# A change to a kernel

A Trainium2 kernel in raw Bass. Each change is traced through the code before it is run; then its result is given, and at the end why.

## The inputs

From the reference program:

~~~python
D_MODEL = 1024
BATCH = 1
SEQ = 1024
DEPTH = 2
GRID_W = 64
CTX_LEN = 256
HEAD_DIM = 64
ROPE_THETA = 10000.0
NORM_EPS = 1e-6
Q_BLOCK = 128
A_HEADS = 4
A_KV_HEADS = 2
B_HEADS = 4
B_QK_DIM = 32
B_V_DIM = 2 * B_QK_DIM
C_HEADS = 8
C_HEAD = 64
C_WIDTH = C_HEADS * C_HEAD
C_DECAY_LORA = 64
C_ICL_LORA = 64
C_GATE_LORA = 128
N_DIR = 2
C_GN_EPS = 64e-5
A_Q = A_HEADS * HEAD_DIM
A_KV = A_KV_HEADS * HEAD_DIM
B_Q = B_HEADS * 2 * B_QK_DIM
B_V = B_HEADS * B_V_DIM
C_SLICE = 3 * C_WIDTH + N_DIR * C_DECAY_LORA + N_DIR * C_ICL_LORA + C_GATE_LORA
IN_SPLITS = (A_Q, A_Q + A_KV, A_Q + 2 * A_KV, A_Q + 2 * A_KV + B_Q, A_Q + 2 * A_KV + 2 * B_Q, A_Q + 2 * A_KV + 2 * B_Q + B_V)
IN_WIDTH = A_Q + 2 * A_KV + 2 * B_Q + B_V + C_SLICE
MIX_WIDTH = A_HEADS * HEAD_DIM + B_HEADS * B_V_DIM + C_WIDTH
N_GROUPS = 4
EXPERTS_PER_GROUP = 8
N_EXPERTS = N_GROUPS * EXPERTS_PER_GROUP
TOP_K = 2
EXPERT_FF = 512
EXPERT_BLOCK = 128
~~~

The reference program's inputs, by name, type and shape:

~~~text
x: float32 [1, 1024, 1024]
c: float32 [1, 1024]
ctx: float32 [1, 256, 1024]
c_ctx: float32 [1024]
w_mod: float32 [2, 1024, 6144]
b_mod: float32 [2, 6144]
g_mix: float32 [2, 1024]
g_ffn: float32 [2, 1024]
w_in: float32 [2, 1024, 3200]
a_q_gain: float32 [2, 64]
a_k_gain: float32 [2, 64]
b_lq1: float32 [2, 32]
b_lk1: float32 [2, 32]
b_lq2: float32 [2, 32]
b_lk2: float32 [2, 32]
b_subln: float32 [2, 64]
c_mu: float32 [2, 1920]
c_w0: float32 [2, 2, 512]
c_w2: float32 [2, 2, 64, 512]
c_a0: float32 [2, 2, 512]
c_a2: float32 [2, 2, 64, 512]
c_g2: float32 [2, 128, 512]
c_k_k: float32 [2, 512]
c_k_a: float32 [2, 512]
c_r_k: float32 [2, 8, 64]
c_ln_w: float32 [2, 512]
c_ln_b: float32 [2, 512]
w_out: float32 [2, 1024, 1024]
r_w_group: float32 [2, 1024, 4]
r_b_group: float32 [2, 4]
r_w_expert: float32 [2, 1024, 32]
r_b_expert: float32 [2, 32]
e_w1: float32 [2, 32, 1024, 512]
e_w3: float32 [2, 32, 1024, 512]
e_w2: float32 [2, 32, 512, 1024]
g_final: float32 [1024]
~~~

## The kernel

This version passes the check below. Parts that the changes do not touch are left out, as marked.

~~~python
from contextlib import ExitStack, contextmanager
import numpy as np
import concourse.bass as bass
from concourse import mybir
F32 = mybir.dt.float32
I32 = mybir.dt.int32
U32 = mybir.dt.uint32
ALU = mybir.AluOpType
ACT = mybir.ActivationFunctionType
AX = mybir.AxisListType
ds = bass.ds
P = 128
D = 1024
DT = D // P
DEPTH = 2
# ... lines 16 to 18 left out
NT = TOK // P
CT = CTX // P
# ... lines 21 to 26 left out
CW = 512
# ... lines 28 to 50 left out
C = 64
# ... lines 52 to 63 left out
def phase(nc, carried=()):
    sems = list(carried)
    with ExitStack() as ctx:
        def sb(name, shape, dt=F32):
            return ctx.enter_context(nc.sbuf_tensor(nc_name(name), shape, dt))
        def sem(name):
            s = nc.alloc_semaphore(nc_name(name))
            sems.append(s)
            return s
# ... lines 73 to 93 left out
    cb, sb = table(32)
# ... lines 95 to 98 left out
    before = [i[:, None] < i[None, :], i[:, None] > i[None, :]]
# ... lines 100 to 120 left out
class Net:
    def __init__(self, nc, ins, out):
        self.ins = ins
        self.out = out
        self.table = {}
        self.x = nc.dram_tensor("s_x", [TOK, D], F32).ap()
        self.mod = nc.dram_tensor("s_mod", [DEPTH, 2, 6 * D], F32).ap()
        self.hT = nc.dram_tensor("s_hT", [NT, P, D], F32).ap()
        self.qkT = nc.dram_tensor("s_qkT", [A_Q + A_KV + 2 * B_Q, TOK], F32).ap()
        self.v = nc.dram_tensor("s_v", [TOK, A_KV + B_V], F32).ap()
        self.y = nc.dram_tensor("s_y", [TOK, D], F32).ap()
        self.scan = nc.dram_tensor("s_scan", [TOK, 9 * CW], F32).ap()
        self.gb = nc.dram_tensor("s_gb", [TOK, 2 * CW], F32).ap()
# ... lines 134 to 200 stand in the diff
QK_W = A_Q + A_KV + 2 * B_Q
QB = QK_W // P
V_W = A_KV + B_V
CHUNK = 480
C_CHUNKS = [(n, CHUNK) for n in range(0, CS, CHUNK)]
A_CHUNKS = [(n, min(CHUNK, ATT - n)) for n in range(0, ATT, CHUNK)]
def heads_of(ap, n=CH):
    return ap.rearrange("p (h d) -> p h d", d=HD)
def input_projection_phase(nc, net, ps, layer):
    ins = net.ins
    LAST = 2 * NT
    SHIFTED = ((0, 112), (112, P - 1))
    with phase(nc) as (sb, sem):
# ... lines 214 to 216 left out
        G, S = sb("G", [P, D]), sb("S", [P, D])
        if FUSE:
            GA, ya, yb = sb("GA", [P, D]), sb("ya", [P, D]), sb("yb", [P, D])
        ga_in, y_in, x_sum, x_st = (sem(n) for n in ("ga_in", "y_in", "x_sum", "x_st"))
        x, h = sb("x", [P, D]), sb("h", [P, D])
# ... lines 222 to 246 left out
        w_in = [sem(f"w_in{c}") for c in range(len(C_CHUNKS))]
# ... lines 248 to 254 left out
        w_ps, a_ps, g_ps, w_added, a_added, g_done, sig_done, l_done = (
            sem(n) for n in ("w_ps", "a_ps", "g_ps", "w_added", "a_added", "g_done", "sig_done", "l_done"))
        ss_done, kroot_done, kka_done, rr_done, kd_done, kd_sum_done, rks_done, bonus_done = (
            sem(n) for n in ("ss_done", "kroot_done", "kka_done", "rr_done", "kd_done", "kd_sum_done", "rks_done",
                             "bonus_done"))
        rv_st, outs_st, gb_st = [sem(f"rv_st{b}") for b in range(2)], sem("outs_st"), sem("gb_st")
        rope_in, v_st = [sem(f"rope_in{b}") for b in range(2)], [sem(f"v_st{b}") for b in range(3)]
        qmean_done, qroot_done, qa_done, b_step, qb_done, qk_ps, qk_done = (
            sem(n) for n in ("qmean_done", "qroot_done", "qa_done", "b_step", "qb_done", "qk_ps", "qk_done"))
        qk_st = [sem(f"qk_st{b}") for b in range(2)]
        no_r = sem("no_r")
        bc = lambda name: ins[name][layer].partition_broadcast(P)
# ... lines 267 to 272 stand in the diff
            return C_CHUNKS if i < NT else A_CHUNKS
        def runs(i, c):
            c0, n = chunks(i)[c]
            if layer < DEPTH - 1 or i % NT >= CT:
                return [(c0, c0 + n)]
            wanted = [(CW, CS)] if i < NT else [(A_Q, A_Q + 2 * A_KV), (A_Q + 2 * A_KV + B_Q, ATT)]
            return [(max(a, c0), min(b, c0 + n)) for a, b in wanted if a < c0 + n and b > c0]
        def chunks_through(i, c):
            return (sum(bool(runs(t, k)) for t in range(i) for k in range(len(chunks(t))))
                    + sum(bool(runs(i, k)) for k in range(c + 1)))
        def chunks_before(i):
# ... lines 284 to 286 left out
        with nc.Block() as block:
            @block.sync
            def _(sp):
# ... lines 290 to 296 left out
                def load_mod(j):
                    m = net.mod[layer][j]
                    if FUSE:
                        at = net.mod[layer - 1][j][5 * D:6 * D]
                        sp.dma_start(GA[:], at.partition_broadcast(P)).then_inc(ga_in, 16)
                    sp.dma_start(G[:], m[D:2 * D].partition_broadcast(P)).then_inc(g_in[j], 16)
                    sp.dma_start(S[:], m[0:D].partition_broadcast(P)).then_inc(g_in[j], 16)
                def load_w(src, c, at, n):
                    cols = ins["w_in"][layer].rearrange("(t p) n -> p t n", p=P)[:, :, at + src:at + src + n]
                    sp.dma_start(w[:, c, :, 0:n], cols).then_inc(w_in[c], 16)
# ... lines 307 to 312 left out
                consts = [(mu, bc("c_mu")), (w2, ins["c_w2"][layer].rearrange("z r c -> (z r) c")),
                          (a2, ins["c_a2"][layer].rearrange("z r c -> (z r) c")), (g2, ins["c_g2"][layer]),
                          (w0, bc("c_w0")), (a0, bc("c_a0")), (kk_g, bc("c_k_k")), (ka_g, bc("c_k_a")),
                          (rk_g, ins["c_r_k"][layer].rearrange("h d -> (h d)").partition_broadcast(P))]
# ... lines 317 to 374 left out
                for i in range(-1, LAST + 2):
# ... lines 376 to 403 left out
                    if i == -1:
                        for buf, src in consts:
                            sp.dma_start(buf[:], src).then_inc(c_in, 16)
                        for at, n, name in ((0, 4, "a_q_gain"), (4, 2, "a_k_gain")):
                            rep = bc(name).unsqueeze(1).broadcast_to([P, n, HD])
                            sp.dma_start(gains[:, at:at + n, :], rep).then_inc(gains_in, 16)
# ... lines 410 to 419 left out
            def _(pool):
                def gather(t):
                    if t > 0:
                        pool.wait_ge(x_sum, t)
                    for j, y in enumerate((ya, yb)):
                        pool.indirect_dma_start(y[:], None, net.ye,
                                                bass.IndirectOffsetOnAxis(net.row[:, t, j:j + 1], 0)
                                                ).then_inc(y_in, 16)
                if FUSE:
                    gather(0)
                pool.memset(minus_half[:], -0.5).then_inc(half_set, 1)
                if layer == DEPTH - 1:
                    for b in range(CT):
# ... lines 433 to 438 stand in the diff
                        last = j in (CT - 1, NT - 1)
                        pool.wait_ge(po_done, chunks_before(j + 1 if last else j + 2))
                        pool.wait_ge(prev_in[j % 2], 48 * (j // 2 + 1))
                        for a, b in SHIFTED:
                            pool.dma_start(pf[j % 2][a:b, :], po[j % 3][a + 1:b + 1, :], accum_op=ALU.add
                                           ).then_inc(next_in, 16)
                        after = ins["k_zero"] if last else po[(j + 1) % 3][0:1, :]
                        pool.dma_start(pf[j % 2][P - 1:P, :], after, accum_op=ALU.add).then_inc(next_in, 16)
                    if FUSE and i + 2 < NT:
                        gather(i + 2)
                    if i + 1 < NT:
# ... lines 450 to 472 left out
                    if a is not None:
# ... lines 474 to 477 left out
                        if a >= CT:
                            RB = slice(A_Q + A_KV, QK_W)
# ... lines 480 to 482 left out
                            n0 = (a - CT) * 3
                            pool.wait_ge(rope_in[a % 2], 16 * ((a - CT) // 2 + 1))
                            if a > CT:
                                pool.wait_ge(qb_done, a - CT)
                            for n in range(2):
                                pool.tensor_tensor(t4[:, :, n, :], x4[:, :, 1 - n, :], s4[:, :, n, :], ALU.mult
                                                   ).then_inc(b_step, 1)
                            pool.wait_ge(b_step, n0 + 2)
                            pool.tensor_tensor(qk[:, B], qk[:, B], rope[:, 0, RB], ALU.mult).then_inc(b_step, 1)
                            pool.wait_ge(b_step, n0 + 3)
# ... lines 493 to 498 stand in the diff
                    if c >= len(chunks(i)) or not 0 <= i < LAST:
                        return
                    c0 = chunks(i)[c][0]
                    if c == 0 and i >= 3:
                        if i - 3 < NT:
                            act.wait_ge(pf_done, i - 2)
                            if i - 2 < NT:
                                act.wait_ge(prev_in[i % 2], 48 * ((i - 2) // 2 + 1))
                        else:
                            act.wait_ge(v_st[i % 3], 32 * len([k for k in range(NT, i - 2) if k % 3 == i % 3]))
# ... lines 509 to 515 left out
                def step(i):
# ... lines 517 to 543 left out
                    if is_tile(j):
                        act.wait_ge(w_added, j + 1)
                        act.wait_ge(a_added, j + 1)
                        act.activation(pre[:], pre[:], ACT.Sigmoid).then_inc(sig_done, 1)
                        if j > 0:
                            act.wait_ge(outs_st, 64 * j)
                        act.wait_ge(sig_done, j + 1)
# ... lines 551 to 558 left out
                    if a is not None:
# ... lines 560 to 571 left out
            def _(dve):
# ... lines 573 to 581 left out
                    dve.drain()
                    dve.scalar_tensor_tensor(ya[:], yb[:], gate[1], ya[:], ALU.mult, ALU.add)
                    dve.drain()
                    if t in (0, CT):
                        dve.wait_ge(ga_in, 16 if t < CT else 32)
                    dve.tensor_tensor(ya[:], ya[:], GA[:], ALU.mult)
                    dve.drain()
                    dve.wait_ge(x_in, 16 * (t + 1))
                    dve.tensor_tensor(x[:], x[:], ya[:], ALU.add).then_inc(x_sum, 1)
                if FUSE:
                    add_experts(0)
# ... lines 593 to 598 stand in the diff
                    dve.tensor_scalar(small[:, 1:2], small[:, 0:1], 1.0 / D, EPS, ALU.mult, ALU.add
                                      ).then_inc(mean_done, 1)
                def norm_row(i):
                    t = i + 1
                    dve.wait_ge(root_done, t + 1)
                    dve.scalar_tensor_tensor(h[:], x[:], small[:, 3:4], G[:], ALU.mult, ALU.mult
                                             ).then_inc(x_used, 1)
                    dve.drain()
                    dve.tensor_tensor(h[:], h[:], S[:], ALU.add).then_inc(h_done, 1)
                def mix(j, part, done):
                    f, cur = pf[j % 2][:, part], po[j % 3][:, part]
# ... lines 610 to 624 left out
                def gates(j):
# ... lines 626 to 628 left out
                    dve.tensor_tensor(pre[:, 0:2, :], ps[:, 6:8, :], w0[:], ALU.add).then_inc(w_added, 1)
                    dve.wait_ge(a_ps, j + 1)
                    dve.tensor_tensor(pre[:, 2:4, :], ps[:, 4:6, :], a0[:], ALU.add).then_inc(a_added, 1)
                def directions(j):
# ... lines 633 to 638 left out
                    dve.wait_ge(sig_done, j + 1)
# ... lines 640 to 683 left out
                        dve.drain()
                        dve.tensor_tensor(qk[:, A], qk[:, A], rope[:, 0, A], ALU.mult)
                        dve.drain()
                        last = dve.tensor_tensor(qk[:, A], qk[:, A], turned[:, A], ALU.add)
                    last.then_inc(qa_done, 1)
                for i in range(-1, LAST + 1):
                    if i + 1 < NT:
                        scale_row(i)
                    if is_tile(i - 3):
                        directions(i - 3)
                    if i == CT - 1:
# ... lines 695 to 700 stand in the diff
                        mix(i - 2, LOW, low_done)
                        mix(i - 2, MAIN, pf_done)
                        key_norm(i - 2)
                    if is_tile(i - 3):
                        bonus(i - 3)
                    if is_tile(i - 2):
                        gates(i - 2)
                    if FUSE and i + 2 < NT:
                        add_experts(i + 2)
                    a = attn_tile(i)
                    if a is not None:
# ... lines 712 to 714 left out
            def _(pe):
                pe.wait_ge(ident_in, 16)
                def project(i, c):
# ... lines 718 to 726 left out
                    if i in (0, CT, NT):
                        pe.wait_ge(w_in[c], 32 if i == NT else 16)
# ... lines 729 to 735 left out
                def turn_rows(t):
# ... lines 737 to 741 left out
                    for b in range(2):
                        for n in range(4):
                            at = (4 * b + n) * P
                            tr = pe.transpose(ps[:, 4 + b, n * P:(n + 1) * P], h[:, at:at + P], ident[:])
                        tr.then_inc(hT_ps, 1)
                def turn_low(j):
                    pe.wait_ge(low_done, j + 1)
                    if j > 0:
                        pe.wait_ge(g_done, j)
                    for n in range(3):
                        at = 3 * CW + n * P
                        tr = pe.transpose(ps[:, 6, n * P:(n + 1) * P], pf[j % 2][:, at:at + P], ident[:])
                    tr.then_inc(lt_ps, 1)
                def lora(j, i):
                    if j == 0:
                        pe.wait_ge(c_in, 16 * 9)
# ... lines 758 to 763 stand in the diff
                    mm.then_inc(w_ps, 1)
                    if i + 1 < NT:
                        pe.wait_ge(hT_done, 2 * (i + 2))
                    if j > 0:
                        pe.wait_ge(a_added, j)
                    for z in range(NZ):
                        q = slice(64 * z, 64 * z + 64)
                        mm = pe.matmul(ps[:, 4 + z, :], lt[q, 1, :], a2[q, :], start=True, stop=True)
                    mm.then_inc(a_ps, 1)
                def gate(j):
                    pe.wait_ge(w_added, j + 1)
                    pe.matmul(ps[:, 6, :], lt[:, 2, :], g2[:], start=True, stop=True).then_inc(g_ps, 1)
                def turn_queries(a):
                    pe.wait_ge(qa_done, a + 1)
                    if a >= CT:
                        pe.wait_ge(qb_done, a - CT + 1)
                    if a > 0:
                        pe.wait_ge(qk_done, 2 * a)
                    pe.wait_ge(a_added, NT)
                    qk = po[(NT + a) % 3]
                    at = [0, 128, 512, 640, 256, 768, 896]
                    for n, c0 in enumerate(at):
# ... lines 786 to 793 stand in the diff
                    if is_tile(i - 2):
                        turn_low(i - 2)
                    project(i, 2)
                    if is_tile(i - 2):
                        lora(i - 2, i)
                    project(i, 3)
                    if is_tile(i - 2):
                        gate(i - 2)
                    a = attn_tile(i)
                    if a is not None:
                        turn_queries(a)
HEADS = 8
GROUPS = 4
# ... lines 807 to 810 left out
def attention_phase(nc, net, ps, layer):
    ins = net.ins
# ... lines 813 to 816 left out
    with phase(nc) as (sb, sem):
# ... lines 818 to 848 left out
        y_mean, y_root, y_done, stored = sem("y_mean"), sem("y_root"), sem("y_done"), sem("stored")
        SCORE = [ps[:, 3 * s:3 * s + 3, :].rearrange("p b n -> p (b n)") for s in range(2)]
        def tiles(eng, n, tile):
# ... lines 852 to 854 left out
            with eng.Fori(0, (n - 2) // 2) as q:
# ... lines 856 to 886 left out
        def load_queries(eng, pt, i, par):
            k = pt.tiles(i)
            if not isinstance(k, int) or k >= 2:
                eng.wait_ge(scores, (k - 1) * MAPS)
# ... lines 891 to 893 left out
            for r in range(2):
                eng.dma_start(qs[par][HD * r:HD * r + HD, 0:GROUPS, :], qa).then_inc(q_in[par], 16)
            for r in range(3):
                eng.dma_start(qs[par][32 * r:32 * r + 32, GROUPS:, :], qb).then_inc(q_in[par], 16)
        with nc.Block() as block:
            @block.sync
            def _(sp):
# ... lines 901 to 909 left out
                sp.sem_inc(stored, 16)
                for n, pt in enumerate(PARTS):
                    def store(i):
                        sp.wait_ge(y_done, pt.tiles(i) + 1)
                        sp.dma_start(rows(net.y, i * P + pt.r0)[:, 0:512], yo[:]).then_inc(stored, 16)
                    def tile(i, par, first, last, nth):
# ... lines 916 to 927 left out
                        if not first:
                            store(i - 1)
                        if last:
                            store(i)
                    tiles(sp, pt.n, tile)
                sp.wait_ge(stored, (n_tiles + 1) * 16)
            @block.gpsimd
            def _(pool):
                for j, src in enumerate(("b_lq1", "b_lq2", "b_lk1", "b_lk2")):
                    pool.dma_start(lam_in[:, j, :], ins[src][layer].partition_broadcast(P)).then_inc(c_in, 16)
                gain = ins["b_subln"][layer].partition_broadcast(P).unsqueeze(1).broadcast_to([P, 4, HD])
# ... lines 939 to 955 left out
            def _(act):
# ... lines 957 to 960 left out
                for pt in PARTS:
                    def exp(i, par, n):
# ... lines 963 to 966 left out
                        act.activation(dst[:, 0:pt.keys], SCORE[n % 2][:, 0:pt.keys], ACT.Exp, bias=nm[:, m:m + 1],
# ... lines 968 to 973 left out
                    def tile(i, par, first, last, nth):
                        for g in range(GROUPS + last):
                            if not first or g > 0:
                                for c in range(1, pt.nc):
                                    at = pt.a_place(first and g == 1, g - 1) + c if g > 0 else pt.nc + c
                                    take(i, g - 1, 0, c, pt.bank(par, first, g - 1, at))
# ... lines 980 to 990 left out
            def _(dve):
# ... lines 992 to 999 left out
                for pt in PARTS:
# ... lines 1001 to 1020 left out
                    def finish(i, par, bank):
# ... lines 1022 to 1028 left out
                        dve.wait_ge(stored, (k + 1) * 16)
# ... lines 1030 to 1067 left out
            def _(pe):
                pe.wait_ge(ident_in, 16)
                for pt in PARTS:
                    def fill(i, par, n, nth):
# ... lines 1072 to 1080 left out
                        for c, k0 in enumerate(range(0, pt.keys, 512)):
                            w = min(512, pt.keys - k0)
                            if r == 0:
                                at, q, kb = slice(64 * (c % 2), 64 * (c % 2) + 64), g, g // 2
                            else:
                                at, q = slice(32 * c, 32 * c + 32), GROUPS + 2 * g + (r - 1)
                                kb = 2 + 2 * g + (r - 1)
                            mm = pe.matmul(SCORE[n % 2][:, k0:k0 + w], qs[par][at, q, :], KT[at, kb, k0:k0 + w],
                                           start=True, stop=True)
                        mm.then_inc(scores, 1)
                    def turn_chunk(i, g, kind, c, bank):
# ... lines 1092 to 1096 left out
                        src = p_b0[g % 2] if kind else p_a
                        for t in range(n):
                            tr = pe.transpose(ps[:, bank, t * P:(t + 1) * P],
                                              src[:, (t0 + t) * P:(t0 + t + 1) * P], ident[:])
                        tr.then_inc(chunk_ps, 1)
                    def weigh(i, g, bank):
                        pe.wait_ge(pT_done, pt.turn(i, g, 1, pt.nc - 1) + 1)
                        for t in range(pt.kt):
                            for kind in range(2):
                                v0 = A_KV + HD * (g % GROUPS) if kind else HD * (g % GROUPS // 2)
                                src = pT_b if kind else pT_a[g % 2]
                                mm = pe.matmul(ps[HD * kind:HD * kind + HD, bank, 0:P], V[:, t, v0:v0 + HD],
                                               src[:, t * P:(t + 1) * P], start=(t == 0), stop=(t == pt.kt - 1),
# ... lines 1110 to 1177 left out
class ScanInputs:
    PAIR = 2
    HALF = (slice(0, C), slice(C, P))
    def __init__(self, nc, net, layer):
        self.nc, self.net, self.layer, self.sems, self.room = nc, net, layer, [], ExitStack()
        def sb(name, shape):
            return self.room.enter_context(nc.sbuf_tensor(nc_name(name), shape, F32))
        def sem(name):
            self.sems.append(nc.alloc_semaphore(nc_name(name)))
            return self.sems[-1]
# ... lines 1188 to 1199 left out
        ins, half = self.net.ins, self.HALF
# ... lines 1201 to 1207 left out
    def load_chunk(self, sp, i, j, lat):
        half = self.HALF
        for z in range(NZ):
            src = self.net.scan[ds(self.row_of(i, j, z, lat), C), :]
            for dst, c0 in ((self.lw[half[z], j, :], SCAN_L + z * CW),
# ... lines 1213 to 1215 left out
                sp.dma_start(dst, src[:, c0:c0 + CW]).then_inc(self.in_sem[j], 16)
    def load_v(self, sp, i, par, lat):
        for j in range(self.PAIR):
            for z in range(NZ):
                src = self.net.scan[ds(self.row_of(i, j, z, lat), C), :]
                sp.dma_start(self.vu[par][self.HALF[1 - z], j, z].rearrange("p h c -> p (h c)"),
                             src[:, SCAN_V:SCAN_V + CW]).then_inc(self.v_in[par], 16)
# ... lines 1223 to 1228 left out
def reserve_scan(nc, net, ps, layer):
    net.ahead = ExitStack()
    net.w_out = net.ahead.enter_context(nc.sbuf_tensor(nc_name("w_out"), [P, DT, D], F32))
    net.w_route = net.ahead.enter_context(nc.sbuf_tensor(nc_name("w_route"), [P, DT, NG + NE], F32))
    net.first = ScanInputs(nc, net, layer)
def scan_phase(nc, net, ps, layer):
    ins = net.ins
    PAIR = 2
# ... lines 1237 to 1240 left out
    with phase(nc, net.first.sems) as (sb, sem):
# ... lines 1242 to 1263 left out
        stored = [sem("stored%d" % j) for j in range(PAIR)]
# ... lines 1265 to 1272 left out
        half = (slice(0, C), slice(C, P))
# ... lines 1274 to 1286 left out
        with nc.Block() as block:
            @block.sync
            def _(sp):
# ... lines 1290 to 1299 left out
                def store(i, lat):
                    if i < SILENT:
                        return
                    for j in range(PAIR):
                        sp.wait_ge(out_done, outs_before(i) * 2 + (j + 1))
                        for z in range(NZ):
                            sp.dma_start(net.yd[z][ds(row_of(i, j, z, lat), C), :], yo[half[z], j, :]
                                         ).then_inc(stored[j], 16)
# ... lines 1308 to 1313 left out
                for i in range(1, PAIRS - 1):
                    load(i + 1, i + 1 >= NL)
                    store(i - 1, i - 1 >= NL)
                    load_v(i + 1, (i + 1) % 2, i + 1 >= NL)
                store(PAIRS - 2, True)
                store(PAIRS - 1, True)
                sp.wait_ge(ahead_in, 48)
                for j in range(PAIR):
                    sp.wait_ge(stored[j], 32 * outs_before(PAIRS))
            @block.gpsimd
            def _(pool):
# ... lines 1325 to 1327 left out
                def load_tables():
                    for name in ("ident", "before", "before_e", "token", "e_col"):
                        pool.dma_start(net.table[name][:], ins["k_" + name]).then_inc(k_in, 16)
                    for name in ("rev", "e_row", "m_row", "iota"):
                        pool.dma_start(net.table[name][:], ins["k_" + name].partition_broadcast(P)).then_inc(k_in, 16)
                    pool.dma_start(net.table["j_row"][:], ins["k_j_row"].partition_broadcast(1)).then_inc(k_in, 16)
                    for l in range(DEPTH):
                        br = net.table["br"][:, l]
                        pool.dma_start(br[:, 0:NG], ins["r_b_group"][l].partition_broadcast(P)).then_inc(k_in, 16)
                        pool.dma_start(br[:, NG:], ins["r_b_expert"][l].partition_broadcast(P)).then_inc(k_in, 16)
                        pool.dma_start(net.table["pos_row"][:, l], ins["k_pos"][l].partition_broadcast(NE)
                                       ).then_inc(k_in, 16)
                        pool.dma_start(net.table["room_row"][:, l], ins["k_room"][l].partition_broadcast(NE)
# ... lines 1341 to 1355 left out
                free = [(b, c) for b in range(min(BLOCKS), NB) for c in range(D // CW)] if layer == 0 else []
# ... lines 1357 to 1371 left out
            def _(act):
                act.wait_ge(c_in, 128)
                def step(i, ahead, behind, par):
# ... lines 1375 to 1407 left out
                    def take_out(j):
# ... lines 1409 to 1411 left out
                        if outs_before(i - 1) > 0:
                            act.wait_ge(stored[j], outs_before(i - 1) * 32)
# ... lines 1414 to 1540 left out
            def _(pe):
                pe.wait_ge(c_in, 128)
                pe.wait_ge(ones_set, 2)
                def step(i, ahead, behind, par):
# ... lines 1545 to 1564 left out
                    def turn(j):
                        for kind, src in enumerate((rat, kbt[par])):
# ... lines 1567 to 1571 left out
                            for h in range(CH):
                                tr = pe.transpose(ps[:, 2 * kind + h // 4, (h % 4) * P:(h % 4 + 1) * P],
                                                  src[:, j, h].rearrange("p z d -> p (z d)"), ident[:])
# ... lines 1575 to 1706 left out
def mix_output_phase(nc, net, ps, layer):
    ins = net.ins
# ... lines 1709 to 1712 left out
    NW, QC = 512, 4
    GROUP_AT = [2, 5, 8] if layer < DEPTH - 1 else []
    strip = lambda c: slice(32 * c, 32 * c + 2)
    with phase(nc) as (sb, sem):
# ... lines 1717 to 1719 left out
        gain = sb("gain", [P, D])
        GA, G, S = sb("GA", [P, 2, D]), sb("G", [P, 2, D]), sb("S", [P, 2, D])
        y = [sb(f"y{b}", [P, D]) for b in range(2)]
        y1, y2 = [sb(f"y1{b}", [P, CW]) for b in range(2)], [sb(f"y2{b}", [P, CW]) for b in range(2)]
        gb = [sb(f"gb{b}", [P, 2, CW]) for b in range(2)]
        x, f = [sb(f"x{b}", [P, D]) for b in range(2)], [sb(f"f{b}", [P, D]) for b in range(2)]
        ysq, xg, fs = sb("ysq", [P, CW]), sb("xg", [P, D]), sb("fs", [P, D])
        yT, fT = sb("yT", [P, DT, P]), sb("fT", [P, DT, P])
        st, small = sb("st", [P, 5, CH]), sb("small", [P, 4])
        if GROUP_AT:
            w_mod = sb("w_mod", [P, DT, QC * NW])
            bias, res = sb("bias", [P, len(GROUP_AT), NW]), sb("res", [P, len(GROUP_AT), NW])
        bias_clear, bias_in, w_mod_in, mod_ps, mod_added, mod_stored = (
            sem(s) for s in ("bias_clear", "bias_in", "w_mod_in", "mod_ps", "mod_added", "mod_stored"))
# ... lines 1734 to 1746 left out
        with nc.Block() as block:
            @block.sync
            def _(sp):
# ... lines 1750 to 1761 left out
                def load_x(t):
                    b = t % 2
                    seg, at = ("ctx", T0 + t) if cond(t) else ("lat", T0 + t - CT)
# ... lines 1765 to 1767 left out
                    sp.dma_start(x[b][:], stream_rows(net, layer, seg, at)).then_inc(x_in[b], 16)
# ... lines 1769 to 1777 left out
            def _(pool):
                bc = lambda ap: ap.partition_broadcast(P)
                pool.dma_start(lnw[:], bc(ins["c_ln_w"][layer])).then_inc(ln_in, 16)
                pool.dma_start(lnb[:], bc(ins["c_ln_b"][layer])).then_inc(ln_in, 16)
                for j in reversed(range(conds)):
                    pool.dma_start(GA[:, j, :], bc(net.mod[layer][j][2 * D:3 * D])).then_inc(mod_in, 16)
                pool.dma_start(gain[:], bc(ins["g_ffn"][layer])).then_inc(mod_in, 16)
                for j in reversed(range(conds)):
                    pool.dma_start(G[:, j, :], bc(net.mod[layer][j][4 * D:5 * D])).then_inc(mod_in, 16)
                    pool.dma_start(S[:, j, :], bc(net.mod[layer][j][3 * D:4 * D])).then_inc(mod_in, 16)
                def load_group(g):
                    cols = slice(g * QC * NW, (g + 1) * QC * NW)
                    src = ins["w_mod"][layer + 1].rearrange("(p t) n -> p t n", t=DT)[:, :, cols]
                    pool.dma_start(w_mod[:], src).then_inc(w_mod_in, 16)
                def store_group(g):
                    for c in range(QC):
                        at = (g * QC + c) * NW
                        pool.dma_start(net.mod[layer + 1][:, at:at + NW], res[strip(c), g, :]).then_inc(mod_stored, 16)
                if GROUP_AT:
                    load_group(0)
                    pool.memset(bias[:], 0.0).then_inc(bias_clear, 1)
                    pool.wait_ge(bias_clear, 1)
                    for g in range(len(GROUP_AT)):
                        for c in range(QC):
                            at = (g * QC + c) * NW
                            src = ins["b_mod"][layer + 1][at:at + NW].partition_broadcast(2)
                            pool.dma_start(bias[strip(c), g, :], src).then_inc(bias_in, 16)
# ... lines 1805 to 1807 left out
                for g in range(len(GROUP_AT)):
                    pool.wait_ge(mod_added, g + 1)
                    store_group(g)
                if GROUP_AT:
                    pool.wait_ge(mod_stored, 16 * QC * len(GROUP_AT))
# ... lines 1813 to 1854 left out
            def _(dve):
# ... lines 1856 to 1875 left out
                def var_x(t):
                    dve.wait_ge(x_sq, t + 1)
                    dve.tensor_scalar(small[:, 1:2], small[:, 0:1], 1.0 / D, EPS, ALU.mult, ALU.add
# ... lines 1879 to 1896 left out
                def norm_y(t):
# ... lines 1898 to 1914 left out
                    dve.tensor_tensor(y[b][:, CW:D], v, gb[b][:, 0, :], ALU.mult)
# ... lines 1916 to 1921 left out
                def add_bias(g):
                    if g == 0:
                        dve.wait_ge(bias_in, 16 * QC * len(GROUP_AT))
                    dve.wait_ge(mod_ps, g + 1)
                    dve.tensor_tensor(res[:, g, :], ps[:, FB + 1, :], bias[:, g, :], ALU.add).then_inc(mod_added, 1)
# ... lines 1927 to 1951 left out
            def _(pe):
# ... lines 1953 to 1969 left out
                def turn_f(t):
# ... lines 1971 to 1973 left out
                    if t in GROUP_AT:
                        pe.wait_ge(mod_added, GROUP_AT.index(t) + 1)
# ... lines 1976 to 1984 left out
                def modulate(g):
                    pe.wait_ge(w_mod_in, 16 * (g + 1))
                    for q in range(DT):
                        for c in range(QC):
                            mm = pe.matmul(ps[strip(c), FB + 1, :], net.act[:, q, :], w_mod[:, q, c * NW:(c + 1) * NW],
                                           start=(q == 0), stop=(q == DT - 1))
                    mm.then_inc(mod_ps, 1)
                pe.wait_ge(ident_in, 16)
                turn_y(0)
                for t in range(n + 1):
# ... lines 1995 to 2002 left out
                    if t in GROUP_AT:
                        modulate(GROUP_AT.index(t))
    net.ahead.close()
def expert_plan(layer):
    left = list(enumerate(ROOM[layer]))
    blocks, ranks, first_unit = [], [], {}
    for group in ORDER[layer]:
        at, spans = 4 * len(blocks), []
        for c in group:
            r = next(i for i, u in left if u == int(c, 16))
            left.remove((r, int(c, 16)))
            spans.append((len(ranks), at, at + int(c, 16)))
            first_unit[r] = at
            ranks.append(r)
            at += int(c, 16)
        for b in range(4 * len(blocks), at, 4):
# ... lines 2019 to 2029 left out
def expert_phase(nc, net, ps, layer):
    ins = net.ins
# ... lines 2032 to 2041 left out
    T = slice(t0, NT)
    with phase(nc) as (sb, sem):
        ident, before, before_e, rev, e_row, m_row, j_row, iota, token, e_col = (
            net.table[s] for s in ("ident", "before", "before_e", "rev", "e_row", "m_row", "j_row", "iota", "token",
                                   "e_col"))
# ... lines 2047 to 2067 left out
        w2 = [sb(f"w2{b}", [P, HF, D]) for b in range(3)]
        xg = [sb(f"xg{b}", [P, D]) for b in range(NX)]
# ... lines 2070 to 2072 left out
        yo = [sb(f"yo{b}", [P, D]) for b in range(2)]
# ... lines 2074 to 2076 left out
        if LAST:
            GA, gain = sb("GA", [P, D]), sb("gain", [P, D])
# ... lines 2079 to 2089 left out
        summed, sq_done, var_done, root_done, o_done, out_stored = (
            sem(s) for s in ("summed", "sq_done", "var_done", "root_done", "o_done", "out_stored"))
# ... lines 2092 to 2104 left out
        stored = [sem(f"stored{b}") for b in range(2)]
# ... lines 2106 to 2112 left out
        def overflow(eng, block):
            used = eng.value_load(net.blocks[0:1, OVER:OVER + 1], min_val=0, max_val=OVER)
            with eng.Fori(0, OVER // TRIO) as g:
                with eng.If(g * TRIO < used):
                    for j in range(TRIO):
                        block(g * TRIO + j)
        with nc.Block() as block:
            @block.sync
            def _(sp):
# ... lines 2122 to 2126 left out
                def load(w, name, e, done):
                    src = ins[name][layer].rearrange("e (p t) f -> e p (t f)", p=P)[ds(e, 1)]
                    sp.dma_start(w[:].rearrange("p t f -> p (t f)"), src.rearrange("o p n -> (o p) n")
# ... lines 2130 to 2156 left out
                if LAST:
                    for w, free, r0 in ((w1, w1_free, CTX), (w3, w3_free, CTX + 4 * P)):
                        sp.wait_ge(free, NE + 1)
                        sp.dma_start(w[2][:].rearrange("p t f -> p (t f)").rearrange("p (a d) -> p a d", d=D),
# ... lines 2161 to 2200 left out
            def _(act):
                if LAST:
                    act.dma_start(GA[:], net.mod[layer][0][5 * D:6 * D].partition_broadcast(P)).then_inc(c_in, 16)
                    act.dma_start(gain[:], ins["g_final"].partition_broadcast(P)).then_inc(c_in, 16)
# ... lines 2205 to 2217 left out
                def store(k, row0, b, free, experts, done):
                    act.wait_ge(down, k + 1)
                    if experts:
                        act.sem_inc(free, experts)
                    if not LAST:
                        act.activation(yo[b][:], ps[:, DN:DN + 2, :], ACT.Copy).then_inc(y_done, 1)
                    act.wait_ge(y_done, k + 1)
                    act.dma_start(rows(net.ye, row0), yo[b][:]).then_inc(done, 16)
                for k in range(K + 1):
# ... lines 2227 to 2230 left out
                    if k > 0:
                        if k > 2 and not LAST:
                            act.wait_ge(stored[(k - 1) % 2], 16 * ((k - 1) // 2))
                        store(k - 1, (k - 1) * P, (k - 1) % 2, w2_free, done_in(k - 1), stored[(k - 1) % 2])
                act.sem_inc(act_step, 1)
                def extra(i):
                    if not LAST:
                        act.wait_ge(stored[0], 16 * ((K + 1) // 2))
                    sigmoid(i + K, 0)
                    turn_h(i + K)
                    store(i + K, (i + K) * P, 0, ov_free, 1, ov_st)
# ... lines 2242 to 2244 left out
                for b in range(2):
                    act.wait_ge(stored[b], 16 * ((K + 1 - b) // 2))
                if LAST:
# ... lines 2248 to 2251 left out
                    for t in range(n):
                        s = stat[t % 2]
                        act.wait_ge(summed, t + 1)
# ... lines 2255 to 2262 left out
            def _(dve):
# ... lines 2264 to 2310 left out
                small = slice(0, NE)
# ... lines 2312 to 2458 left out
                def put_row(k):
                    if k > 1:
                        dve.wait_ge(stored[k % 2], 16 * (k // 2))
# ... lines 2462 to 2471 left out
                def extra(i):
# ... lines 2473 to 2479 left out
                    if LAST:
                        dve.wait_ge(stored[0], 16 * ((K + 1) // 2))
# ... lines 2482 to 2484 left out
                def add_rows(t):
# ... lines 2486 to 2490 left out
                    dve.tensor_tensor(ya[t], ya[t], xf[t], ALU.add).then_inc(summed, 1)
# ... lines 2492 to 2497 left out
                for t in range(n + 1 if LAST else 0):
# ... lines 2499 to 2502 left out
                    if t < n:
                        s = stat[t % 2]
                        dve.wait_ge(sq_done, t + 1)
                        dve.tensor_scalar(s[:, 1:2], s[:, 0:1], 1.0 / D, EPS, ALU.mult, ALU.add).then_inc(var_done, 1)
            @block.tensor
            def _(pe):
# ... lines 2509 to 2533 left out
                def turn_x(x):
                    for t in range(DT):
                        tr = pe.transpose(ps[:, XB + t // 4, (t % 4) * P:(t % 4 + 1) * P], x[:, t:D:DT], ident[:])
# ... lines 2537 to 2548 left out
                def arrived(w_in, k):
                    for p, _, _, first, _ in blocks[k]:
                        if first:
                            pe.wait_ge(w_in[p % 3], 16 * (p // 3 + 1))
                def put_out(k):
# ... lines 2554 to 2557 left out
                    for c in range(2):
                        mm = product(DN + c, hT, w2, strips(blocks[k]), HF, slice(c * 512, (c + 1) * 512))
# ... lines 2560 to 2562 left out
                for k in range(K):
# ... lines 2564 to 2567 left out
                    mm = product(UP, xT, w1, strips(blocks[k]), DT, slice(0, FF))
# ... lines 2569 to 2573 left out
                    product(UP + 1, xT, w3, strips(blocks[k]), DT, slice(0, FF)).then_inc(up, 1)
# ... lines 2575 to 2582 left out
                def extra(i):
# ... lines 2584 to 2587 left out
                    product(UP, xT, w1, whole, DT, slice(0, FF))
                    product(UP + 1, xT, w3, whole, DT, slice(0, FF)).then_inc(up, 1)
# ... lines 2590 to 2592 left out
                    for c in range(2):
                        mm = product(DN + c, hT, w2, whole, HF, slice(c * 512, (c + 1) * 512))
                    mm.then_inc(down, 1)
                overflow(pe, extra)
INPUTS = ["x", "c", "ctx", "c_ctx", "w_mod", "b_mod", "g_mix", "g_ffn", "w_in", "a_q_gain", "a_k_gain",
# ... lines 2598 to 2621 left out
def build(nc, ins, out):
    net = Net(nc, ins, out)
    with (nc.psum_tensor("ps", [P, 8, 512], F32) as ps_t, nc.sbuf_tensor("logits", [P, NT, NG + NE], F32) as logits,
          nc.sbuf_tensor("gate", [P, NT, 2], F32) as gate, nc.sbuf_tensor("row", [P, NT, 2], U32) as row,
          nc.sbuf_tensor("blocks", [1, OVER + 1 + NE], I32) as blocks, nc.sbuf_tensor("act", [P, DT, 2], F32) as act):
        ps = ps_t[:]
        net.act = act
        net.logits, net.gate, net.row, net.blocks = logits, gate, row, blocks
# ... lines 2630 to 2635 left out
    for layer in range(DEPTH):
# ... lines 2637 to 2640 left out
def kernel(**inputs):
# ... lines 2642 to 2644 left out
    arrays, ins = {}, {}
    for name, a in {**{n: inputs[n] for n in INPUTS}, **constants()}.items():
        a = np.ascontiguousarray(a)
        arrays[f"in_{name}"] = a
        ins[name] = nc.dram_tensor(f"in_{name}", a.shape, mybir.dt.from_np(a.dtype), kind="ExternalInput").ap()
    out = nc.dram_tensor("out_0", (1, SEQ, D), F32, kind="ExternalOutput").ap()
    build(nc, ins, out)
    return run_bass_kernel_spmd(nc, [arrays], core_ids=[0]).results[0]["out_0"]
~~~

## The check

Each version is built for the chip and then run in the instruction-level simulator with its race detector on. The run must end, and the outputs must be finite and agree with the reference within bounds. A version can fail by a data race, a semaphore race, a deadlock, NaN or inf, wrong values, a read of memory that it has not written, or a refusal by the build. The simulator fills memory that was never written with NaN and refuses most reads of bytes that still belong to an earlier tile. The race detector takes semaphore waits and drains, with what follows from them, as order. Queue order serves between TensorE's matmuls and transposes, except in the row-tile case below; on another engine it does not order a compute instruction's write after an earlier compute instruction's read, whatever the distance. It also counts as data races, when nothing orders them, two engines on one PSUM bank and 32-partition quadrant, reads included; two matmuls from different row tiles of one tiling mode into one bank and quadrant; and two Pool instructions in which different Q7 cores both read or both write the same 16 partitions, the cores being counted from each operand's start partition. A wait on an engine's compute instruction covers its earlier compute instructions. Most reads of SBUF or PSUM bytes last written under another tensor's name are refused, padding included.

## Change 1, to the kernel above

~~~diff
--- before.py
+++ after.py
@@ -134,67 +134,65 @@
         self.yd = nc.dram_tensor("s_yd", [NZ, TOK, CW], F32).ap()
         self.f = nc.dram_tensor("s_f", [TOK, D], F32).ap()
         self.ye = nc.dram_tensor("s_ye", [NB * P, D], F32).ap()
+MOD_N, MOD_C = 512, 4
+THIRD = MOD_N * MOD_C
+def strip(c):
+    return slice(32 * c, 32 * c + 2)
 def modulation_phase(nc, net, ps):
-    NW = 512
-    NCH = 6 * D // NW
-    QC = 4
-    NBK = NCH // QC
-    WB = 4
     ins = net.ins
     with phase(nc) as (sb, sem):
         cond = sb("cond", [P, 2, DT])
         sig = sb("sig", [P, 2, DT])
         act = net.act
-        wt = [sb(f"wt{b}", [P, 6 * D]) for b in range(WB)]
-        bias = sb("bias", [P, NBK, NW])
-        res = sb("res", [P, NBK, NW])
-        cond_in, sig_done, act_done, b_in = sem("cond_in"), sem("sig_done"), sem("act_done"), sem("b_in")
-        w_in = [sem(f"w_in{b}") for b in range(WB)]
-        w_used, added, stored = (sem(n) for n in ("w_used", "added", "stored"))
-        chunk = lambda t, c: t[32 * (c % QC):32 * (c % QC) + 2, c // QC, :]
-        def store(eng, first):
-            for c in range(first, NCH, 2):
-                eng.wait_ge(added, c + 1)
-                eng.dma_start(net.mod[0][:, c * NW:(c + 1) * NW], chunk(res, c)).then_inc(stored, 16)
+        wt = [sb(f"wt{n}", [P, THIRD]) for n in range(DT)]
+        bias = sb("bias", [P, MOD_N])
+        res = sb("res", [P, MOD_N])
+        cond_in, sig_done, act_done, b_clear, b_in = (
+            sem(n) for n in ("cond_in", "sig_done", "act_done", "b_clear", "b_in"))
+        w_in = [sem(f"w_in{n}") for n in range(DT)]
+        summed, added, stored = (sem(n) for n in ("summed", "added", "stored"))
         with nc.Block() as block:
             @block.sync
             def _(sp):
                 sp.dma_start(cond[:, 0, :], ins["c"].rearrange("o (p t) -> p (o t)", t=DT)).then_inc(cond_in, 16)
                 sp.dma_start(cond[:, 1, :], ins["c_ctx"].rearrange("(p t) -> p t", t=DT)).then_inc(cond_in, 16)
                 for n in range(DT):
-                    if n >= WB:
-                        sp.wait_ge(w_used, n - WB + 1)
-                    src = ins["w_mod"][0].rearrange("(p t) n -> p t n", t=DT)[:, n, :]
-                    sp.dma_start(wt[n % WB][:], src).then_inc(w_in[n % WB], 16)
-                store(sp, 0)
+                    src = ins["w_mod"][0].rearrange("(p t) n -> p t n", t=DT)[:, n, 0:THIRD]
+                    sp.dma_start(wt[n][:], src).then_inc(w_in[n], 16)
+                sp.wait_ge(added, 1)
+                for c in range(0, MOD_C, 2):
+                    sp.dma_start(net.mod[0][:, c * MOD_N:(c + 1) * MOD_N], res[strip(c), :]).then_inc(stored, 16)
+                sp.wait_ge(stored, MOD_C * 16)
             @block.scalar
             def _(act_e):
                 act_e.wait_ge(cond_in, 32)
                 act_e.activation(sig[:], cond[:], ACT.Sigmoid).then_inc(sig_done, 1)
-                for c in range(NCH):
-                    src = ins["b_mod"][0][c * NW:(c + 1) * NW].partition_broadcast(2)
-                    act_e.dma_start(chunk(bias, c), src).then_inc(b_in, 16)
-                store(act_e, 1)
-                act_e.wait_ge(stored, NCH * 16)
+                act_e.wait_ge(b_clear, 1)
+                for c in range(MOD_C):
+                    src = ins["b_mod"][0][c * MOD_N:(c + 1) * MOD_N].partition_broadcast(2)
+                    act_e.dma_start(bias[strip(c), :], src).then_inc(b_in, 16)
+                act_e.wait_ge(added, 1)
+                for c in range(1, MOD_C, 2):
+                    act_e.dma_start(net.mod[0][:, c * MOD_N:(c + 1) * MOD_N], res[strip(c), :]).then_inc(stored, 16)
             @block.vector
             def _(dve):
+                dve.memset(bias[:], 0.0).then_inc(b_clear, 1)
+                dve.memset(ps[:, 0, :], 0.0).then_inc(b_clear, 1)
                 dve.wait_ge(sig_done, 1)
                 dve.tensor_tensor(act[:].rearrange("p t j -> p j t"), cond[:], sig[:], ALU.mult).then_inc(act_done, 1)
-                dve.wait_ge(b_in, NCH * 16)
-                dve.wait_ge(w_used, DT)
-                for c in range(NCH):
-                    q = slice(32 * (c % QC), 32 * (c % QC) + 2)
-                    dve.tensor_tensor(chunk(res, c), ps[q, c // QC, :], chunk(bias, c), ALU.add).then_inc(added, 1)
+                dve.wait_ge(b_in, MOD_C * 16)
+                dve.wait_ge(summed, 1)
+                dve.tensor_tensor(res[:], ps[:, 0, :], bias[:], ALU.add).then_inc(added, 1)
             @block.tensor
             def _(pe):
                 pe.wait_ge(act_done, 1)
+                pe.wait_ge(b_clear, 2)
                 for n in range(DT):
-                    pe.wait_ge(w_in[n % WB], (n // WB + 1) * 16)
-                    for c in range(NCH):
-                        q = slice(32 * (c % QC), 32 * (c % QC) + 2)
-                        mm = pe.matmul(ps[q, c // QC, :], act[:, n, :], wt[n % WB][:, c * NW:(c + 1) * NW],
+                    pe.wait_ge(w_in[n], 16)
+                    for c in range(MOD_C):
+                        mm = pe.matmul(ps[strip(c), 0, :], act[:, n, :], wt[n][:, c * MOD_N:(c + 1) * MOD_N],
                                        start=(n == 0), stop=(n == DT - 1))
-                    mm.then_inc(w_used, 1)
+                mm.then_inc(summed, 1)
 FIRST = {"ctx": 0, "lat": CT}
 SCAN_R, SCAN_V, SCAN_A, SCAN_B, SCAN_K, SCAN_L = 0, CW, 2 * CW, 3 * CW, 5 * CW, 7 * CW
 DECAY = float(np.exp(np.float32(-0.5)))
@@ -267,6 +265,12 @@
         R, K, V = (lambda j, c=c: pf[j % 2][:, c * CW:(c + 1) * CW] for c in range(3))
         LOW, MAIN = slice(3 * CW, CS), slice(0, 3 * CW)
         A, B = slice(0, A_Q + A_KV), slice(A_Q + A_KV + V_W - B_V, QK_W + V_W - B_V)
+        PIECES = (6 * D // THIRD - 1) * DT if layer == 0 else 0
+        if PIECES:
+            w_mod, res = sb("w_mod", [P, THIRD]), sb("res", [P, MOD_N])
+        wm_in, wm_used, res_clear, bank_clear, res_in, mod_added, mod_stored = (
+            sem(n) for n in ("wm_in", "wm_used", "res_clear", "bank_clear", "res_in", "mod_added", "mod_stored"))
+        piece_of = lambda i: i - 1 if 0 <= i - 1 < PIECES else None
         is_tile = lambda j: 0 <= j < NT
         segment = lambda t: ("ctx", t) if t < CT else ("lat", t - CT)
         def chunks(i):
@@ -433,6 +437,28 @@
                         pool.memset(po[b][:, 0:CW], 0.0).then_inc(no_r, 1)
                     pool.wait_ge(no_r, CT)
                 pool.wait_ge(half_set, 1)
+                def load_piece(n):
+                    if n > 0:
+                        pool.wait_ge(wm_used, n)
+                    third = 1 + n // DT
+                    src = ins["w_mod"][0].rearrange("(p t) n -> p t n", t=DT)[:, n % DT, third * THIRD:(third + 1) * THIRD]
+                    pool.dma_start(w_mod[:], src).then_inc(wm_in, 16)
+                def load_bias(g):
+                    for c in range(MOD_C):
+                        at = (1 + g) * THIRD + c * MOD_N
+                        pool.dma_start(res[strip(c), :], ins["b_mod"][0][at:at + MOD_N].partition_broadcast(2)
+                                       ).then_inc(res_in, 16)
+                def store_mod(g):
+                    pool.wait_ge(mod_added, DT * (g + 1))
+                    for c in range(MOD_C):
+                        at = (1 + g) * THIRD + c * MOD_N
+                        pool.dma_start(net.mod[0][:, at:at + MOD_N], res[strip(c), :]).then_inc(mod_stored, 16)
+                    pool.wait_ge(mod_stored, 16 * MOD_C * (g + 1))
+                if PIECES:
+                    pool.memset(res[:], 0.0).then_inc(res_clear, 1)
+                    pool.wait_ge(res_clear, 1)
+                    load_bias(0)
+                    load_piece(0)
                 def step(i):
                     j = i - 2
                     if is_tile(j):
@@ -493,6 +519,14 @@
                             pool.tensor_tensor(qk[:, B], qk[:, B], turned[:, RB], ALU.add).then_inc(qb_done, 1)
                 for i in range(-1, LAST + 1):
                     step(i)
+                    n = piece_of(i)
+                    if n is not None:
+                        if n + 1 < PIECES:
+                            load_piece(n + 1)
+                        if n % DT == DT - 1:
+                            store_mod(n // DT)
+                            if n + 1 < PIECES:
+                                load_bias(n // DT + 1)
             @block.scalar
             def _(act):
                 def take_po(i, c):
@@ -593,6 +627,14 @@
                 set_gain(1)
                 if layer == DEPTH - 1:
                     dve.wait_ge(no_r, CT)
+                if PIECES:
+                    dve.memset(ps[:, 7, :], 0.0).then_inc(bank_clear, 1)
+                def add_piece(n):
+                    if n % DT == 0:
+                        dve.wait_ge(res_in, 16 * MOD_C * (n // DT + 1))
+                    dve.wait_ge(wm_used, n + 1)
+                    dve.drain()
+                    dve.tensor_tensor(res[:], res[:], ps[:, 7, :], ALU.add).then_inc(mod_added, 1)
                 def scale_row(i):
                     t = i + 1
                     dve.wait_ge(sq_done, t + 1)
@@ -695,6 +737,8 @@
                         set_gain(0)
                     if i + 1 < NT:
                         norm_row(i)
+                    if piece_of(i) is not None:
+                        add_piece(piece_of(i))
                     if i == 2:
                         dve.wait_ge(c_in, 16 * 9)
                     if is_tile(i - 2):
@@ -758,6 +802,8 @@
                     pe.wait_ge(lt_done, 3 * (j + 1))
                     if j > 0:
                         pe.wait_ge(w_added, j)
+                    if piece_of(i) is not None:
+                        pe.wait_ge(mod_added, piece_of(i) + 1)
                     for z in range(NZ):
                         q = slice(64 * z, 64 * z + 64)
                         mm = pe.matmul(ps[:, 6 + z, :], lt[q, 0, :], w2[q, :], start=True, stop=True)
@@ -786,8 +832,23 @@
                         tr = pe.transpose(ps[:, 4 + n // 4, (n % 4) * P:(n % 4 + 1) * P], qk[:, c0:c0 + P], ident[:])
                         if n in (3, QB - 1):
                             tr.then_inc(qk_ps, 1)
+                def modulate(i):
+                    n = piece_of(i)
+                    if n is None:
+                        return
+                    pe.wait_ge(bank_clear, 1)
+                    pe.wait_ge(wm_in, 16 * (n + 1))
+                    if i >= 3:
+                        pe.wait_ge(w_added, min(i - 2, NT))
+                    if n > 0:
+                        pe.wait_ge(mod_added, n)
+                    for c in range(MOD_C):
+                        mm = pe.matmul(ps[strip(c), 7, :], net.act[:, n % DT, :], w_mod[:, c * MOD_N:(c + 1) * MOD_N],
+                                       start=True, stop=True)
+                    mm.then_inc(wm_used, 1)
                 for i in range(-1, LAST + 1):
                     project(i, 0)
+                    modulate(i)
                     project(i, 1)
                     if i + 1 < NT:
                         turn_rows(i + 1)
~~~

### Trace

1. The hunks in order.
   - Modulation phase: only columns 0:2048 of `net.mod[0]`. It touches eight `wt` of [P, 2048], `bias` and `res` of [P, 512], PSUM bank 0, and `b_clear`, `b_in`, `summed`, `added`, `stored`.
   - Projection setup: `PIECES`, `w_mod`, `res`, seven semaphores, `piece_of`.
   - Pool setup: `load_piece`, `load_bias`, `store_mod`, and a memset of `res`.
   - Pool loop: piece loads, stores and bias loads after `step(i)`.
   - DVE setup: a memset of bank 7, and `add_piece`.
   - DVE loop: `add_piece` after `norm_row`.
   - PE `lora`: a wait on `mod_added`.
   - PE: `modulate(i)` into bank 7 between `project(i, 0)` and `project(i, 1)`.

2. Modulation counts. THIRD = 2048 and MOD_C = 4, so the columns written are 0:2048. The next phase's `load_mod` reads `m[D:2 * D]` and `m[0:D]`, which is exactly 0:2048. Each `wt[n]` has its own buffer and semaphore, so no reuse wait is needed and `w_in[n]` at 16 is one full DMA. `stored` gets 2 × 16 from SP and 2 × 16 from ACT. SP waits for 64, the full total.

3. Does the full-partition add in modulation read unwritten or unordered bytes? DVE writes `bias`, then bank 0, each incrementing `b_clear`. ACT waits for 1 before its bias DMAs; PE waits for 2 before its matmuls. The add waits for `b_in` 64 and `summed` 1, so both memsets reach it through ACT and PE. `b_clear` at 1 can only be met by the first DVE memset, since one in-order engine makes both increments. Rows outside the strips hold 0. Closed by `pe.wait_ge(b_clear, 2)`.

4. PSUM flags in bank 0. The four strips start at partitions 0, 32, 64 and 96, with M = 2. At n = 0 all four matmuls use `start=True` in one bank. The Trainium skill's PSUM page gives the zero region as the bank times the quadrants written, so each start clears only its own quadrant. The groups stay separate, and all matmuls span the full 128 rows, so there are no differing row tiles.

5. Piece range. NT = 10, CT = 2, LAST = 20, and PIECES = (6144/2048 − 1) × 8 = 16. `piece_of(i)` gives 0..15 for i = 1..16, inside `range(-1, 21)` on all three engines. Piece n takes k-row `n % 8` of third `1 + n // 8`. At n = 15 the columns are 4096:6144. The layout `(p t)` matches `cond`'s layout and `net.act[:, n % DT, :]`. `net.act` is allocated in `build` and was written in modulation, under that same tensor.

6. `w_mod` reuse. `load_piece(0)` needs no wait. After step i = 1, `load_piece(1)` waits for `wm_used` 1, raised by the last matmul of piece 0. PE at i = 2 waits for `wm_in` 32, and the second DMA began only after PE had consumed the first. At n = 15 no load follows. One buffer, one DMA in flight, so partial counts cannot mix.

7. `res` on Pool and DVE. The memset is followed by `wait_ge(res_clear, 1)`, then four bias DMAs giving 64. `add_piece(0)` waits for 64, which also orders the memset. At i = 8, n = 7, Pool waits for `mod_added` 8, stores four strips, waits for `mod_stored` 64, then loads the second bias. `add_piece(8)` waits for `res_in` 128 before touching `res`. At n = 15 the waits are 16 and 128. Could an add at n = 8 overtake the store? No: the bias DMAs that raise `res_in` come after the `mod_stored` wait.

8. Same-engine accumulation. `add_piece(n)` reads `res` that `add_piece(n - 1)` wrote; `dve.drain()` stands directly before it. It reads one PSUM operand and one SBUF operand, all fp32, which is legal on VectorE. Rows outside the strips pick up bank 7 contents: zeros from the memset first, later finite `lora` products. They are never stored.

9. Bank 7 at the first trips. DVE clears it and raises `bank_clear`; PE waits for that at i = 1. The only other bank 7 writer printed is `lora`, through `ps[:, 6 + z, :]`, first at i = 2, later in PE order. `turn_rows` uses banks 4 and 5, `turn_low` and `gate` bank 6, `turn_queries` 4 and 5. The bank of `project` is in lines left out.

10. Bank 7 in a middle trip, i = 5, n = 4. `modulate(5)` waits for `w_added` 3, meaning `gates(2)`, the reader of `lora(2)` at i = 4. It also waits for `mod_added` 4, the read of piece 3. DVE then adds piece 4, giving `mod_added` 5. `lora(3, 5)` waits for `mod_added` 5, writes bank 7, and `gates(3)` raises `w_added` to 4, which `modulate(6)` needs. At i = 12, min(10, 10) = 10 is the last `gates(9)`. At i = 13..16 only `mod_added` matters. At i = 2 there is no `w_added` wait, and no earlier `lora` exists. Every switch between PE and DVE has a wait. `lora` z = 1 sits on rows 64:128 while `modulate` uses all rows, but these waits order that pair too.

11. Can the new waits form a cycle? DVE in trip i waits for PE's `modulate(i)`. That needs DVE trip i − 1 (`gates(i - 3)`, `add_piece(n - 1)`) and Pool's load at the end of Pool trip i − 1. Pool's load in trip i − 1 waits for `modulate(i - 1)`. PE's `lora` in trip i waits for `add_piece` in DVE trip i, placed before `mix(i - 2)` and so before anything that needs this `lora`. Pool's waits in step(i) on `po_done` at `chunks_before(j + 2)` = tiles below i, and on `prev_in`, need earlier trips. At i = 8 `store_mod` needs `add_piece(7)`, in DVE trip 8, before that trip's pool-dependent mixing. Each edge points to an earlier trip or an earlier place in the same trip. ACT gains no wait. The hidden waits of `project` are left out; the printed skew shows no edge back.

12. DRAM. Stores write columns 2048 and up of both rows, while `load_mod` reads below 2048, so they are disjoint. The gates and shifts at 2D and above are first read in `mix_output_phase` or a later phase, and both stores are awaited through `mod_stored`.

13. Space. Layer 0 gains 8192 + 2048 = 10240 bytes per partition. Under `FUSE`, `GA`, `ya` and `yb` take 12288 bytes in a phase that reads `net.mod[layer - 1]` and `net.ye`, which points to layer 1 only. `FUSE`'s definition is left out, but if layer 0 lacks those buffers, it stays below layer 1's fitting total. Modulation shrinks from 96 KiB of weights to 64 KiB.

14. Names. The module-level `strip` matches the local lambda in the mix phase. `res` and `w_mod` exist only with `PIECES`, and every use is guarded by `PIECES` or `piece_of`. Layer 1 has PIECES = 0, so no piece work runs there.

15. Weighing. No fault follows from the printed lines. The riskiest new access is `modulate` overwriting bank 7 while `gates` may still read it. It is closed by `pe.wait_ge(w_added, min(i - 2, NT))`, with `pe.wait_ge(mod_added, piece_of(i) + 1)` closing the reverse direction. The remaining doubt is a hidden bank 7 user, a hidden wait or the space total. The forecast is a pass.

Verdict before the run: it passes the check (chance of passing: 86 in 100).

### Result

The version passed the check. It also gave the right result on a Trainium2 chip.

## Why change 1 passed

A near version failed with a semaphore race:

~~~text
SemaphoreRace: DVE (I-1292) increments semaphore 173:res_clear_1 from 1 to 2 and is not ordered after Pool (I-536)'s wait for it >= 1, which can be met by Pool (I-534) (incremented it to 1) and also by this update: on hardware the wait may pass after either.
~~~

From that version to this one:

~~~diff
--- before.py
+++ after.py
@@ -269,6 +269,6 @@
         if PIECES:
             w_mod, res = sb("w_mod", [P, THIRD]), sb("res", [P, MOD_N])
-        wm_in, wm_used, res_clear, res_in, mod_added, mod_stored = (
-            sem(n) for n in ("wm_in", "wm_used", "res_clear", "res_in", "mod_added", "mod_stored"))
+        wm_in, wm_used, res_clear, bank_clear, res_in, mod_added, mod_stored = (
+            sem(n) for n in ("wm_in", "wm_used", "res_clear", "bank_clear", "res_in", "mod_added", "mod_stored"))
         piece_of = lambda i: i - 1 if 0 <= i - 1 < PIECES else None
         is_tile = lambda j: 0 <= j < NT
@@ -629,5 +629,5 @@
                     dve.wait_ge(no_r, CT)
                 if PIECES:
-                    dve.memset(ps[:, 7, :], 0.0).then_inc(res_clear, 1)
+                    dve.memset(ps[:, 7, :], 0.0).then_inc(bank_clear, 1)
                 def add_piece(n):
                     if n % DT == 0:
@@ -837,5 +837,5 @@
                     if n is None:
                         return
-                    pe.wait_ge(res_clear, 2)
+                    pe.wait_ge(bank_clear, 1)
                     pe.wait_ge(wm_in, 16 * (n + 1))
                     if i >= 3:
~~~

Two engines prepare memory for the pieces. Pool clears `res` and waits on its own clear before the bias DMAs; DVE clears bank 7, and PE waits for that before `modulate`. The place most easily broken is the pairing of clear and wait. Here `dve.memset(ps[:, 7, :], 0.0).then_inc(bank_clear, 1)` leaves `res_clear` with a single incrementer, so `pool.wait_ge(res_clear, 1)` can only mean Pool's memset.

In the near version the DVE memset also incremented `res_clear`, and PE waited for 2. The message names it: DVE (I-1292) takes the semaphore from 1 to 2 and is not ordered after Pool (I-536)'s wait for >= 1, which Pool (I-534) or DVE can meet. The deciding rule comes from the message and the stated check: a wait that different unordered increments can meet is a race. As the detector judges it, Pool could start the bias DMAs with its memset still in flight, which could erase bias.

Bank 7 reuse holds as well. `pe.wait_ge(w_added, min(i - 2, NT))` keeps `modulate` behind the `gates` read, and `pe.wait_ge(mod_added, piece_of(i) + 1)` keeps `lora` behind the piece read.

The trace in hindsight. The forecast was right. Step 10 carried it: at i = 5 the waits recount to `w_added` 3, `mod_added` 4, then `mod_added` 5 before `lora`. Steps 7 and 9 quote the `res_clear` and `bank_clear` waits, but neither says that each semaphore has one incrementer. That is the near version's fault; step 3 made such an argument only for `b_clear`. Steps 9, 11 and 13 rested on left-out lines (the bank of `project`, hidden waits, `FUSE`), and the tile count of step 5 on an unprinted `TOK`. The pass settles those doubts as far as the check goes: no conflict on bank 7, no cycle, and enough space. The correct result on the chip agrees.

To carry over. When a change adds set-up clears by two engines, count the incrementers of each semaphore: a wait for 1 by one engine on its own clear needs a semaphore that no unordered engine also increments.
